# A change to a kernel

A Trainium2 kernel in raw Bass. Each change is traced through the code before it is run; then its result is given, and at the end why.

## The inputs

From the reference program:

~~~python
D_MODEL = 1024
BATCH = 1
SEQ = 256
DEPTH = 1
HEAD_DIM = 64
N_HEADS_MOBA = 8
N_HEADS_SB = 8
D_MOBA = N_HEADS_MOBA * HEAD_DIM
D_SB = N_HEADS_SB * HEAD_DIM
MOBA_BLOCK = 256
MOBA_TOP_K = 3
Q_CHUNK = 128
ROPE_THETA = 500000.0
ROPE_DIM = HEAD_DIM // 4
D_FF = 2816
FFN_RES = 0.5
EPS = 1e-6
D_IN = 3 * D_MOBA + 3 * D_SB + 2 * D_MODEL
NEG = -1e30
DEPTH_2 = 2
CHUNK = 64
N_MEM = 256
A_GROUPS = 4
A_GROUP_DIM = 128
A_WIDTH = A_GROUPS * A_GROUP_DIM
A_BLOCK = 128
FOX_HEADS = 8
FOX_HEAD_DIM = 64
FOX_WIDTH = FOX_HEADS * FOX_HEAD_DIM
Q_BLOCK = 128
POOL_WINDOWS = (2, 4, 8, 16)
POOL_GROUP_DIM = 128
POOL_WIDTH = len(POOL_WINDOWS) * POOL_GROUP_DIM
CONV_WIDTH = 512
CONV_K = 3
MIX_WIDTH = 1024
EVEN_IN = 2 * A_WIDTH + 3 * FOX_WIDTH + FOX_HEADS
ODD_IN = POOL_WIDTH + 3 * CONV_WIDTH
XA_HEADS = 4
XA_HEAD_DIM = 128
XA_WIDTH = XA_HEADS * XA_HEAD_DIM
D_FF_2 = -(-(8 * D_MODEL) // (3 * 256)) * 256
N_EVEN = (DEPTH_2 + 1) // 2
N_ODD = DEPTH_2 // 2
def setup_inputs(seed=0):
    out = dict(first_inputs(seed))
    for name, value in second_inputs(seed + 1).items():
        if name != "x":
            out[name + "_2"] = value
    return out
def setup_inputs(seed=0):
    import zlib
    import numpy as np
    out = dict(_drawn_inputs(seed))
    spreads = {}
    factors = {'b_gate': 8.0,
     'g_xa_2': 8.0,
     'g_mem_2': 5.558,
     'xa_gq_2': 8.0,
     'xa_gk_2': 8.0,
     'e_g_qn_2': 5.912,
     'e_g_kn_2': 5.207,
     'o_s_pool_2': 2.95}
    for name, (base, spread) in spreads.items():
        noise = np.random.default_rng([zlib.crc32(name.encode()), seed]).standard_normal(out[name].shape)
        drawn = base * np.exp(spread * noise) if base else spread * noise
        out[name] = __import__('jax').numpy.asarray(drawn.astype(out[name].dtype))
    for name, factor in factors.items():
        out[name] = (out[name] * factor).astype(out[name].dtype)
    return out
~~~

## The kernel

This version passes the check below. Parts that the changes do not touch are left out, as marked.

~~~python
from contextlib import ExitStack
import numpy as np
import concourse.bass as bass
from concourse import mybir
from concourse.alu_op_type import AluOpType as ALU
# ... lines 6 to 11 stand in the diff
T = 256
NT = T // P
D = 1024
KT = D // P
FF = 2816
FC = 256
NFC = FF // FC
NEG = -1e30
EPS = 1e-6
ROPE_HALF = 8
POOL_WINDOWS = (2, 4, 8, 16)
UNIT = 1024
NRAW = 3
NSPLIT = 6
WARM_UP = (8, 2)
LEAD = 4
STREAM = [("ffn0", 66), ("w_in", 40), ("branch_sb", 4), ("branch_moba", 4), ("w_out", 8),
          ("ffn1", 66), ("mem_k0", 4), ("mem_v0", 4), ("e_in", 20), ("mem_k1", 4), ("mem_v1", 4), ("e_out", 8),
          ("xq0", 4), ("xo0", 4), ("ffn2", 66), ("o_in", 16), ("o_out", 8), ("xq1", 4), ("xo1", 4), ("ffn3", 66)]
FIRST = {}
TOTAL = 0
# ... lines 33 to 86 left out
def two_block_kernel(nc, d, out):
    ctx = ExitStack()
    with ctx:
        def sb(name, shape, dt=F32):
            return ctx.enter_context(nc.sbuf_tensor("sb_" + name, shape, dt))
        def sem(name):
            return ctx.enter_context(nc.semaphore(name))
# ... lines 94 to 97 left out
        aTh = sb("aTh", [P, KT, T], F32R)
        aTl = sb("aTl", [P, KT, T], F32R)
        yTh = sb("yTh", [P, KT, T], F32R)
        yTl = sb("yTl", [P, KT, T], F32R)
        hTh = sb("hTh", [P, 2, T], F32R)
        hTl = sb("hTl", [P, 2, T], F32R)
# ... lines 104 to 109 left out
        scores = sb("scores", [P, 2, 384])
        probs = sb("probs", [P, 4, 512])
        probsT = sb("probsT", [P, 2, 512])
# ... lines 113 to 121 left out
        ws_raw = probs[:, 0, :].rearrange("p (g s) -> p g s", g=4)
# ... lines 123 to 139 left out
        logf = sb("logf", [P, NT, 8])
        logt = sb("logt", [P, NT, 8])
        pos_i = sb("pos_i", [P, NT], I32)
        pos_f = sb("pos_f", [P, NT])
        invf = sb("invf", [P, ROPE_HALF])
        ang = sb("ang", [P, NT, ROPE_HALF])
        turn = sb("turn", [P, NT, ROPE_HALF])
        turn_h = sb("turn_h", [P, NT, ROPE_HALF], F32R)
        turn_l = sb("turn_l", [P, NT, ROPE_HALF])
        turn_p = sb("turn_p", [P, NT, ROPE_HALF])
        sin_t = sb("sin_t", [P, NT, ROPE_HALF])
        cos_t = sb("cos_t", [P, NT, ROPE_HALF])
        zf = z[:, :, :, :].rearrange("p t m c -> p (t m c)")
        gf = gates[:, :, :].rearrange("p t c -> p (t c)")
        final_gain = zf[:, 0:D]
        gvB = z[:, 1, 5, :]
        mem_x = gf[:, 0:NT * D].rearrange("p (t c) -> p t c", t=NT)
        kTm = [gf[:, D * l:D * l + D].rearrange("p (h t) -> p h t", h=4) for l in range(2)]
        memT = gf[:, NT * D:].rearrange("p (k t) -> p k t", k=KT)
        band = gf[:, NT * D:NT * D + 4 * 384].rearrange("p (g t) -> p g t", g=4)
# ... lines 160 to 165 stand in the diff
        rope = shared[:, 1536:2048].rearrange("p (j h c) -> p j h c", j=4, h=16)
        aug = shared[:, :].rearrange("p (m t h c) -> p m t h c", m=2, t=NT, h=8)
        kz = [probs[:, 0:2, :], shared[:, 0:1024].rearrange("p (t c) -> p t c", t=NT)]
        vm = [vm0[:, :, :], shared[:, 1024:2048].rearrange("p (t c) -> p t c", t=NT)]
        qkf = qkT[:, :, :, :].rearrange("p m h t -> p (m h t)")
        augT = qkf[:, :].rearrange("p (m h t) -> p m h t", m=2, h=8)
        qTx = qkT[:, 0, :, :]
        poolT = qkT[:, 0, :, :]
        convT = qkT[:, 1, :, :]
        xgT = qkf[:, 2 * 1024:2 * 1024 + 4 * 258].rearrange("p (b t) -> p b t", b=4)
        bank = [ctx.enter_context(nc.psum_tensor(f"bank{i}", [P, 512], F32)) for i in range(8)]
        def kview(ap):
            return ap.rearrange("(k p) n -> p k n", p=P)
        ffn_w = [tuple(kview(d[n][l]) for n in names) for names, l in (
            (("ffn1_w_gate", "ffn1_w_up", "ffn1_w_down"), 0),
            (("ffn2_w_gate", "ffn2_w_up", "ffn2_w_down"), 0),
            (("w_gate_2", "w_up_2", "w_down_2"), 0),
            (("w_gate_2", "w_up_2", "w_down_2"), 1))]
        ffn_alpha = [0.5, 0.5, 1.0, 1.0]
        FFN_NORM = [0, 2, 5, 8]
# ... lines 186 to 189 left out
                     6: (7, COL["g_mix_2"] + 8), 7: (8, COL["g_xa_2"] + 8), 8: (9, COL["g_ffn_2"] + 8)}
        MEM1_FILL = 4
        AFTER_OUT = (2, 4, 5, 7, 8)
        loaded = [sem(f"loaded{i}") for i in range(NRAW)]
        high_done = sem("high_done")
        low_done = sem("low_done")
        units_used = sem("units_used")
        x_loaded = [sem(f"x_loaded{i}") for i in range(3)]
        first_loaded = sem("first_loaded")
        first_high = sem("first_high")
        first_low = sem("first_low")
        x_ready = sem("x_ready")
        x_pre = sem("x_pre")
        xt_psum = sem("xt_psum")
        a_high = sem("a_high")
        a_low = sem("a_low")
        ssq_done = sem("ssq_done")
        rstd_ready = sem("rstd_ready")
        silu_done = sem("silu_done")
        h_ready = sem("h_ready")
# ... lines 210 to 215 stand in the diff
        rows_set = sem("rows_set")
        gain_in = sem("gain_in")
        vecs_psum = sem("vecs_psum")
        m0_high = sem("m0_high")
        m0_low = sem("m0_low")
        km_psum = sem("km_psum")
        km_evac = [sem("km_evac_a"), sem("km_evac_d")]
        sb_gated = sem("sb_gated")
        vecs_ready = sem("vecs_ready")
        const_set = sem("const_set")
        pos_in = sem("pos_in")
        ang_ready = sem("ang_ready")
        cos_arg = sem("cos_arg")
        rope_tab = sem("rope_tab")
        rope_done = sem("rope_done")
        bias_in = sem("bias_in")
        small_in = sem("small_in")
        ws_in = sem("ws_in")
        ws_psum = sem("ws_psum")
        ws_copied = sem("ws_copied")
# ... lines 236 to 323 left out
        def head_cols(h):
            return slice(64 * h, 64 * h + 64)
        xv = d["x"][0].rearrange("(t p) c -> p t c", p=P)
        block = ctx.enter_context(nc.Block())
        @block.sync
        def _(sp):
            def free_raw(u, c=0):
                if u >= NRAW:
                    sp.wait_ge(low_done, u - NRAW + 1 + 6 * c)
            def load_square(u, w, k0, n0):
                free_raw(u)
                for j in range(2):
                    sp.dma_start(raw[:, u % NRAW, 512 * j:512 * j + 512],
                                 w[:, k0 + j, n0:n0 + 512]).then_inc(loaded[u % NRAW], 16)
            def load_chunk(u, w, n0, kts=KT):
                for i in range(kts // 2):
                    load_square(u + i, w, 2 * i, n0)
            def load_quarters(u, w):
                for i, (kq, h) in enumerate(QUARTERS):
                    free_raw(u + i)
                    for j in range(2):
# ... lines 345 to 354 stand in the diff
                free_raw(u, c)
                for j in range(2):
                    sp.dma_start(raw[:, u % NRAW, 512 * j:512 * j + 512],
                                 ffn_w[f][2][:, bass.ds(k, 1), 512 * j:512 * j + 512])\
                      .then_inc(loaded[u % NRAW], 16)
            def load_ffn(f):
                u = FIRST[f"ffn{f}"]
                for i in range(4):
                    if f == 0 and i == 0:
                        load_first_unit()
                    else:
# ... lines 366 to 376 stand in the diff
                for k in range(2):
                    for g in range(2):
                        sp.dma_start(raw[:, 0, 512 * k + FC * g:512 * k + FC * g + FC], ffn_w[0][g][:, k, 0:FC])\
                          .then_inc(first_loaded if k == 0 else loaded[0], 16)
            sp.dma_start(x[:, :, 0:T], xv[:, :, 0:T]).then_inc(x_loaded[0], 16)
            load_ffn(0)
            w_in, w_sb, w_mo = kview(d["w_in"][0]), kview(d["w_branch_sb"][0]), kview(d["w_branch_moba"][0])
            w_o = kview(d["w_out"][0])
            for m, n0 in enumerate(W_IN_COLS):
                load_chunk(FIRST["w_in"] + 4 * m, w_in, n0)
            for n in range(2):
                load_chunk(FIRST["branch_sb"] + 2 * n, w_sb, 512 * n, 4)
            for i, (n, g) in enumerate(OUT_MOBA):
                load_square(FIRST["branch_moba"] + i, w_mo, 2 * g, 512 * n)
            for i, (n, g) in enumerate(OUT_8):
                load_square(FIRST["w_out"] + i, w_o, 2 * g, 512 * n)
            load_ffn(1)
            e_in, e_out = kview(d["e_w_in_2"][0]), kview(d["e_w_out_2"][0])
            wkv = [kview(d["xa_wkv_2"][l]) for l in range(2)]
            wq = [kview(d["xa_wq_2"][l]) for l in range(2)]
            wo = [kview(d["xa_wo_2"][l]) for l in range(2)]
            load_chunk(FIRST["mem_k0"], wkv[0], 0)
# ... lines 399 to 419 left out
            for n in range(2):
                for t in range(NT):
                    sp.wait_ge(x_ready, 32 + 2 * n + t + 1)
                    sp.dma_start(ov[:, t, 512 * n:512 * n + 512], x[:, t, 512 * n:512 * n + 512])\
                      .then_inc(stored, 16)
            sp.wait_ge(stored, 64)
        @block.gpsimd
        def _(pool):
# ... lines 428 to 476 left out
            for _ in range(2):
                link(pool.tensor_scalar(turn[:], ang[:], float(1.0 / (2.0 * np.pi)), MAGIC, ALU.mult, ALU.add))
                link(pool.tensor_scalar(turn[:], turn[:], MAGIC, None, ALU.subtract))
                link(pool.tensor_copy(turn_h[:], turn[:]))
                link(pool.tensor_tensor(turn_l[:], turn[:], turn_h[:].bitcast(F32), ALU.subtract))
                for part in two_pi_parts():
                    for n_part in (turn_h[:].bitcast(F32), turn_l[:]):
                        link(pool.tensor_scalar(turn_p[:], n_part, part, None, ALU.mult))
                        link(pool.tensor_tensor(ang[:], ang[:], turn_p[:], ALU.subtract))
# ... lines 486 to 522 left out
        def _(act):
# ... lines 524 to 528 left out
            def copy(dst, src, scale=1.0):
                return act.activation(dst, src, ACT.Copy, scale=scale)
            def split(u, c=0):
                u = u + LEAD
                if isinstance(c, int):
                    u, c = u + 6 * c, 0
                    if u >= TOTAL:
                        return
                act.wait_ge(loaded[u % NRAW], 32 * (u // NRAW + 1) + 64 * c)
                if u >= NSPLIT:
                    act.wait_ge(units_used, u - NSPLIT + 1 + 6 * c)
                copy(wh[:, u % NSPLIT, :], raw[:, u % NRAW, :]).then_inc(high_done, 1)
# ... lines 541 to 543 left out
            def xt_high_pair(norm, g):
                col = NORM_FILL[norm][1]
                act.wait_ge(xt_psum, 4 * norm + g + 1)
                for j in range(2):
                    copy(aTh[:, 2 * g + j, :], bank[6 + g % 2][:, T * j:T * j + T],
                         vecs[:, col + 2 * g + j:col + 2 * g + j + 1]).then_inc(a_high, 1)
            def xt_high(norm, half):
                for g in (2 * half, 2 * half + 1):
                    xt_high_pair(norm, g)
            squares = [0]
            def junk_free():
                if squares[0]:
                    act.wait_ge(ssq_done, squares[0])
            def token_ssq(stat, src):
                for t in range(NT):
                    junk_free()
                    squares[0] += 1
                    act.activation(junk[:], src[:, t, :], ACT.Square,
                                   accum_out=ssq[:, 2 * stat + t:2 * stat + t + 1]).then_inc(ssq_done, 1)
            def rs(stat, t):
                return rstd[:, 2 * stat + t:2 * stat + t + 1]
            def rstd_known(stat):
                act.wait_ge(rstd_ready, RSTD_ORDER[stat] + 1)
            def load_tables(number):
                act.add_instruction(mybir.InstLoadActFuncSet(name=nc.get_next_instruction_name(), act_func_set_id=number))
            def ffn(f, tail=None):
                u, norm = FIRST[f"ffn{f}"], FFN_NORM[f]
                def silu_step(c, first_bank=0):
# ... lines 572 to 588 stand in the diff
                        split(u - 1)
                    xt_high(norm, 1)
                split(u)
                token_ssq(norm, x)
                load_tables(SILU_SET)
                split(u + 1)
                rstd_known(norm)
# ... lines 596 to 605 stand in the diff
            act.dma_start(ident[:], d["c_ident"]).then_inc(ident_in, 16)
            act.dma_start(gain_rows, d["ffn1_norm"][0].rearrange("(k p) -> k p", p=P)).then_inc(gain_in, 16)
            act.dma_start(x[:, :, T:512], xv[:, :, T:512]).then_inc(x_loaded[1], 16)
            load_tables(SILU_SET)
            act.wait_ge(vecs_psum, 1)
            copy(vecs[:, 0:KT], bank[2][:, 0:KT]).then_inc(vecs_ready, 1)
            act.wait_ge(vecs_ready, 1)
            xt_high_pair(0, 0)
            act.wait_ge(first_loaded, 32)
            copy(wh[:, 0, 0:512], raw[:, 0, 0:512]).then_inc(first_high, 1)
            act.wait_ge(loaded[0], 32)
            copy(wh[:, 0, 512:UNIT], raw[:, 0, 512:UNIT]).then_inc(high_done, 1)
            xt_high_pair(0, 1)
            splits(1 - LEAD, 2)
            xt_high(0, 1)
            split(3 - LEAD)
            def rest_of_vecs():
                act.wait_ge(vecs_psum, 2)
                copy(vecs[:, KT:NCOL], bank[7][:, KT:NCOL]).then_inc(vecs_ready, 1)
                act.wait_ge(vecs_ready, 2)
            ffn(0, rest_of_vecs)
# ... lines 627 to 637 left out
            copy(wsT[:, :, :], bank[4][:, :]).then_inc(ws_copied, 1)
            splits(u0 + 1, 3)
            rstd_known(1)
            def qt_evac(at, k, scale):
                act.wait_ge(at.qt_psum, 2 * k + 1)
                copy(qkT[:, k, 0:2, :], bank[6][:, :], scale).then_inc(at.qt_evac_a, 1)
            for m in range(6):
# ... lines 645 to 659 left out
                copy(z[:, 0, m, :], bank[W_IN_BANKS[m]][:, :], rs(1, 0)).then_inc(mix_evac_a, 1)
            def scores_step(at, heads, i):
                kind, _ = heads[i]
                act.wait_ge(at.s_read, i + 1)
                if kind == "sb":
                    s = soft[:, i % 2, :]
                    link(act.activation(s, scores[:, i % 2, :], ACT.Abs))
# ... lines 667 to 671 left out
                for t, (a, b) in enumerate(((0, P), (P, 3 * P))):
                    ins = act.activation(probs[:, i % 4, a:b], scores[:, i % 2, a:b], ACT.Exp,
                                         bias=rneg[:, i % 2, t:t + 1], accum_out=rsum[:, i % 2, t:t + 1])
                ins.then_inc(at.sm_exp, 1)
            def stick_step(at, heads, i):
# ... lines 677 to 681 left out
                act.activation(probs[:, i % 4, 0:384], scores[:, i % 2, :], ACT.Exp).then_inc(at.sb_probs, 1)
            def pt_step(at, i, width, src=bank[6]):
# ... lines 684 to 686 left out
                copy(probsT[:, i % 2, 0:width], src[:, 0:width]).then_inc(at.pt_evac, 1)
            def y_step(at, i, kt0):
# ... lines 689 to 692 left out
                copy(yTh[:, kt0 + j, :], bank[7][:, T * (j % 2):T * (j % 2) + T]).then_inc(at.y_high, 1)
# ... lines 694 to 715 left out
            def merged_high(half):
                for g in (2 * half, 2 * half + 1):
                    act.wait_ge(mgt_psum, g + 1)
                    copy(yTh[:, 2 * g:2 * g + 2, :], bank[MERGED_BANKS[g]][:, :]).then_inc(mgt_high, 1)
# ... lines 720 to 723 left out
            def memory_high():
                for g in (0, 2):
                    act.wait_ge(mt_psum, g + 1)
                    copy(memT[:, 2 * g:2 * g + 2, :], bank[MEM_BANKS[g]][:, :]).then_inc(mt_evac[0], 1)
                for k in range(KT):
                    act.wait_ge(mt_evac[k // 2 % 2], k // 4 + 1)
                    col = COL["g_mem_2"] + k
                    copy(yTh[:, k, :], memT[:, k, :], vecs[:, col:col + 1]).then_inc(m0_high, 1)
# ... lines 732 to 736 left out
            def evac(n_units, bank_, stat, dst, done, func=ACT.Copy, tiles=(0,)):
                act.wait_ge(units_used, n_units)
                for t in tiles:
                    ins = act.activation(dst[:, t, :], bank[bank_ + t][:, :], func, scale=rs(stat, t))
                ins.then_inc(done, 1)
            head_squares_n = [0]
            def head_squares(src, done, dst=junk[:]):
                for sem_, n in done:
                    act.wait_ge(sem_, n)
# ... lines 746 to 749 left out
                act.activation(dst.rearrange("p (t c) -> p t c", t=NT), src, ACT.Square).then_inc(sq_done, 1)
            def km_high(l):
                act.wait_ge(km_psum, 2 * l + 1)
                copy(kTm[l][:, 0:2, :], bank[6][:, :], vecs[:, COL["xa_gk_2"] + l:COL["xa_gk_2"] + l + 1])\
# ... lines 754 to 758 left out
            copy(wf_hl[:, :, 0:8], wf[:, :, :]).then_inc(wf_high, 1)
# ... lines 760 to 788 left out
            def aug_evac(m, g, gain):
                act.wait_ge(fox_at.qt_psum, 4 * m + g + 1)
                copy(augT[0:66, m, 2 * g:2 * g + 2, :], bank[6][0:66, :], vecs[0:66, gain:gain + 1])\
# ... lines 792 to 803 left out
            def memory_high_1(i):
                act.wait_ge(units_used, u0 + 17 + i)
                for k in (2 * i, 2 * i + 1):
                    col = COL["g_mem_2"] + KT + k
                    copy(aTh[:, k, :], memT[:, k, :], vecs[:, col:col + 1]).then_inc(a_high, 1)
# ... lines 809 to 814 left out
            for g in range(2):
                act.wait_ge(ya_psum, g + 1)
                copy(yTh[:, 2 * g:2 * g + 2, :], bank[6 + g][:, :]).then_inc(ya_high, 1)
# ... lines 818 to 828 left out
            def cross(l):
# ... lines 830 to 836 left out
                for h in range(2):
                    act.wait_ge(units_used, u + 3 + h)
                    c = slice(256 * h, 256 * h + 256)
                    copy(z[:, 0, 0, c], bank[4 - 4 * h][:, 0:256], rs(norm, 0)).then_inc(even_evac_a, 1)
                    head_squares(z[:, :, 0, c], ((even_evac_a, 6 + 2 * l + h), (even_evac_d, 4 + 2 * l + h)), junk[:, 0:512])
                    act.wait_ge(at.qt_psum, 2 * l + h + 1)
                    copy(qTx[:, 2 * h:2 * h + 2, :], bank[6 + h][:, :], vecs[:, COL["xa_gq_2"] + l:COL["xa_gq_2"] + l + 1])\
                        .then_inc(at.qt_evac_a, 1)
                for i in range(7):
# ... lines 846 to 849 left out
                    if i < 4:
                        act.wait_ge(at.s_read, 4 * l + i + 1)
                        for t in range(NT):
                            ins = act.activation(probs[:, i, T * t:T * t + T], bank[2 + i][:, T * t:T * t + T],
# ... lines 854 to 857 left out
                    if 3 <= i:
                        act.wait_ge(at.pv_psum, 4 * l + i - 2)
                        copy(yTh[:, i - 3, :], bank[XA_Y_BANKS[(i - 3) % 2]][:, 0:T]).then_inc(at.y_high, 1)
# ... lines 861 to 873 left out
            copy(poolT[:, 0:2, :], bank[4][:, :]).then_inc(pool_evac[0], 1)
            splits(u0 + 6, 2)
            for g in range(4):
                act.wait_ge(yc_psum, g // 2 + 1)
                copy(yTh[:, g, :], bank[6 + g // 2][:, T * (g % 2):T * (g % 2) + T],
# ... lines 879 to 884 left out
            copy(xgT[:, 0:2, 2:258], bank[4][:, :]).then_inc(xgt_evac[0], 1)
# ... lines 886 to 888 left out
            for g in range(2):
                act.wait_ge(yd_ready, g + 1)
                copy(yTh[:, 4 + 2 * g:6 + 2 * g, :], convT[:, 2 * g:2 * g + 2, :]).then_inc(yd_high, 1)
# ... lines 892 to 895 left out
        def _(dve):
# ... lines 897 to 903 left out
            def split(u, c=0):
                u = u + LEAD
                if isinstance(c, int):
                    u, c = u + 6 * c, 0
                    if u >= TOTAL:
                        return
                dve.wait_ge(high_done, u + 1 + 6 * c)
                dve.tensor_tensor(wl[:, u % NSPLIT, :], raw[:, u % NRAW, :],
                                  wh[:, u % NSPLIT, :].bitcast(F32), ALU.subtract).then_inc(low_done, 1)
# ... lines 913 to 915 left out
            def xt_low_pair(norm, g):
                fill, col = NORM_FILL[norm]
                dve.wait_ge(a_high, 8 * fill + 2 * g + 2)
                for j in range(2):
                    k = 2 * g + j
                    dve.scalar_tensor_tensor(aTl[:, k, :], bank[6 + g % 2][:, T * j:T * j + T],
                                             vecs[:, col + k:col + k + 1], aTh[:, k, :].bitcast(F32),
                                             ALU.mult, ALU.subtract).then_inc(a_low, 1)
# ... lines 924 to 926 left out
            def hand_over(alpha, banks, ready, done, norm, last_units):
# ... lines 928 to 932 left out
                for half in range(2):
                    if half == 0 and ready[0] == ready[1]:
                        sem_, n = ready[0]
                        dve.wait_ge(sem_, n)
# ... lines 937 to 939 left out
                    else:
                        for t in range(NT):
                            sem_, n = ready[2 * half + t]
                            dve.wait_ge(sem_, n)
                            update(half, t, 0, 512).then_inc(done, 1)
                    if left:
                        split(left.pop(0))
                    if norm is not None:
                        xt_low(norm, half)
                for u in left:
                    split(u)
            def hand_over_units(first, n_first, n_second, banks, norm, n_left=1):
                a, b = (units_used, FIRST[first] + n_first), (units_used, FIRST[first] + n_second)
                hand_over(1.0, banks, [a, a, b, b], x_ready, norm,
                          range(FIRST[first] + n_second - n_left, FIRST[first] + n_second))
            def ffn(f, done, norm_after, tail=None):
                u, norm = FIRST[f"ffn{f}"], FFN_NORM[f]
                def mul_step(c, first_bank=0):
                    for t in range(NT):
                        dve.wait_ge(silu_done, 2 * NFC * f + t + 1 + 2 * c)
                        dve.scalar_tensor_tensor(hid[:, t, :], bank[first_bank + t][:, FC:2 * FC], rs(norm, t),
                                                 silu[:, t, :], ALU.mult, ALU.mult).then_inc(h_ready, 1)
# ... lines 962 to 981 stand in the diff
                hand_over(ffn_alpha[f], [2, 4], [(acc_done, 3 * f + 1), (acc_done, 3 * f + 2), (acc_done, 3 * f + 3),
                                                 (units_used, u + 66)], done, norm_after, [u + 65])
            dve.wait_ge(vecs_ready, 1)
            xt_low_pair(0, 0)
            dve.wait_ge(first_high, 1)
            dve.tensor_tensor(wl[:, 0, 0:512], raw[:, 0, 0:512], wh[:, 0, 0:512].bitcast(F32), ALU.subtract)\
               .then_inc(first_low, 1)
            dve.wait_ge(high_done, 1)
            dve.tensor_tensor(wl[:, 0, 512:UNIT], raw[:, 0, 512:UNIT], wh[:, 0, 512:UNIT].bitcast(F32), ALU.subtract)\
               .then_inc(low_done, 1)
            xt_low_pair(0, 1)
            splits(1 - LEAD, 2)
            xt_low(0, 1)
            split(3 - LEAD)
            def rest_of_vecs():
                dve.wait_ge(vecs_ready, 2)
                col = COL["e_g_qn_2"]
                link(dve.tensor_scalar(vecs[0:64, col:col + 1], vecs[0:64, col:col + 1], 0.125, None, ALU.mult))
            ffn(0, x_ready, 1, rest_of_vecs)
            u0 = FIRST["w_in"]
            dve.wait_ge(rstd_ready, RSTD_ORDER[1] + 1)
            dve.wait_ge(consts_in, 48)
            def evac(n_units, bank_, stat, dst, done):
                dve.wait_ge(units_used, n_units)
                dve.tensor_scalar(dst[:, 1, :], bank[bank_ + 1][:, :], rs(stat, 1), None, ALU.mult).then_inc(done, 1)
# ... lines 1007 to 1010 left out
            def rotate():
# ... lines 1012 to 1014 left out
                for t in range(NT):
# ... lines 1016 to 1023 left out
                    dve.tensor_tensor(x1, rope[:, 0], rope[:, 1], ALU.subtract)
# ... lines 1025 to 1044 left out
            def scores_step(at, heads, i):
# ... lines 1046 to 1055 left out
                s = scores[:, i % 2, :]
# ... lines 1057 to 1063 left out
            def weights_step(at, heads, i):
                kind, _ = heads[i]
                n_sb = sum(k == "sb" for k, _ in heads)
                if kind == "sb":
                    s, q = scores[:, i % 2, :], sp_sum
# ... lines 1069 to 1074 left out
                    dve.tensor_tensor(s, s, csum[:, :], ALU.subtract).then_inc(at.arg_done, 1)
# ... lines 1076 to 1078 left out
                for t, (a, b) in enumerate(((0, P), (P, 384))):
                    ins = dve.tensor_scalar(probs[:, i % 4, a:b], probs[:, i % 4, a:b], rinv[:, i % 2, t:t + 1], None, ALU.mult)
                ins.then_inc(at.sm_probs, 1)
            def y_step(at, i, kt0):
# ... lines 1083 to 1086 left out
                dve.tensor_tensor(yTl[:, kt0 + j, :], bank[7][:, T * (j % 2):T * (j % 2) + T],
                                  yTh[:, kt0 + j, :].bitcast(F32), ALU.subtract).then_inc(at.y_low, 1)
# ... lines 1089 to 1128 left out
            def merged_low(half):
                for g in (2 * half, 2 * half + 1):
                    dve.wait_ge(mgt_high, g + 1)
                    dve.tensor_tensor(yTl[:, 2 * g:2 * g + 2, :], bank[MERGED_BANKS[g]][:, :],
                                      yTh[:, 2 * g:2 * g + 2, :].bitcast(F32), ALU.subtract).then_inc(mgt_low, 1)
# ... lines 1134 to 1142 left out
            def memory_low():
# ... lines 1144 to 1147 left out
                for k in range(KT):
                    dve.wait_ge(m0_high, k + 1)
                    col = COL["g_mem_2"] + k
                    dve.scalar_tensor_tensor(yTl[:, k, :], memT[:, k, :], vecs[:, col:col + 1],
                                             yTh[:, k, :].bitcast(F32), ALU.mult, ALU.subtract).then_inc(m0_low, 1)
# ... lines 1153 to 1168 left out
            def head_scale(n, slot, heads, src, dst):
# ... lines 1170 to 1173 left out
                for t in range(NT):
                    ins = dve.tensor_tensor(dst[:, t], s[:, t], r[:, t, :].unsqueeze(2).broadcast_to([P, heads, w]), ALU.mult)
# ... lines 1176 to 1184 left out
            dve.tensor_tensor(wf_hl[:, :, 8:16], wf[:, :, :], wf_hl[:, :, 0:8].bitcast(F32), ALU.subtract).then_inc(wf_low, 1)
# ... lines 1186 to 1213 left out
            dve.scalar_tensor_tensor(logf[:, :, :], logf[:, :, :], 0.0, logt[:, :, :], ALU.min, ALU.subtract).then_inc(f_ready, 1)
# ... lines 1215 to 1243 left out
            def memory_low_1(i):
                for k in (2 * i, 2 * i + 1):
                    col = COL["g_mem_2"] + KT + k
                    dve.wait_ge(a_high, 8 * MEM1_FILL + k + 1)
                    dve.scalar_tensor_tensor(aTl[:, k, :], memT[:, k, :], vecs[:, col:col + 1],
                                             aTh[:, k, :].bitcast(F32), ALU.mult, ALU.subtract).then_inc(a_low, 1)
# ... lines 1250 to 1266 left out
            for g in range(2):
                dve.wait_ge(ya_high, g + 1)
                dve.tensor_tensor(yTl[:, 2 * g:2 * g + 2, :], bank[6 + g][:, :], yTh[:, 2 * g:2 * g + 2, :].bitcast(F32),
                                  ALU.subtract).then_inc(ya_low, 1)
# ... lines 1271 to 1286 left out
            def cross(l):
# ... lines 1288 to 1299 left out
                for i in range(7):
# ... lines 1301 to 1310 left out
                    if 1 <= i < 5:
# ... lines 1312 to 1314 left out
                        for t in range(NT):
                            p = probs[:, j, T * t:T * t + T]
# ... lines 1317 to 1320 left out
                    for j in {4: (0, 1), 5: (2,), 6: (3,)}.get(i, ()):
                        dve.wait_ge(at.y_high, 4 * l + j + 1)
                        dve.tensor_tensor(yTl[:, j, :], bank[XA_Y_BANKS[j % 2]][:, 0:T], yTh[:, j, :].bitcast(F32),
                                          ALU.subtract).then_inc(at.y_low, 1)
# ... lines 1325 to 1338 left out
            for g in range(4):
                dve.wait_ge(yc_high, 2 * (g // 2) + 2)
                dve.scalar_tensor_tensor(yTl[:, g, :], bank[6 + g // 2][:, T * (g % 2):T * (g % 2) + T],
                                         vecs[:, COL["o_s_pool_2"] + g:COL["o_s_pool_2"] + g + 1],
                                         yTh[:, g, :].bitcast(F32), ALU.mult, ALU.subtract).then_inc(yc_low, 1)
# ... lines 1344 to 1369 left out
            for g in range(2):
                dve.wait_ge(yd_high, g + 1)
                dve.tensor_tensor(yTl[:, 4 + 2 * g:6 + 2 * g, :], convT[:, 2 * g:2 * g + 2, :],
                                  yTh[:, 4 + 2 * g:6 + 2 * g, :].bitcast(F32), ALU.subtract).then_inc(yd_low, 1)
# ... lines 1374 to 1378 left out
        def _(pe):
            def tok(t):
                return slice(P * t, P * t + P)
            def products(dst, lh, ll, w_hi, w_lo, start, stop):
                pe.matmul(dst, lh, w_hi, start=start, stop=False)
                pe.matmul(dst, lh, w_lo, start=False, stop=False)
                return pe.matmul(dst, ll, w_hi, start=False, stop=stop)
            def square(u, k0, lh, ll, banks, start, stop, c=0, halfway=None):
                pe.wait_ge(low_done, u + 1 + 6 * c)
                order = [(j, t) for j in range(2) for t in range(NT)]
                for j, t in order:
                    if (j, t) == (1, 0) and halfway is not None:
# ... lines 1391 to 1395 left out
            def first_unit():
                for k in range(2):
# ... lines 1398 to 1402 left out
                    for t in range(NT):
                        pe.matmul(bank[FFN_FIRST_BANK[0] + t][:, :], aTh[:, k, tok(t)], wh[:, 0, w], start=k == 0, stop=False)
                    for t in range(NT):
                        pe.matmul(bank[FFN_FIRST_BANK[0] + t][:, :], aTl[:, k, tok(t)], wh[:, 0, w], start=False, stop=False)
                    pe.wait_ge(first_low if k == 0 else low_done, 1)
                    for t in range(NT):
                        ins = pe.matmul(bank[FFN_FIRST_BANK[0] + t][:, :], aTh[:, k, tok(t)], wl[:, 0, w], start=False, stop=False)
                ins.then_inc(units_used, 1)
            def chunk(u, banks, ready=None, lh=aTh, ll=aTl, before=None, begun=0):
                for i in range(begun, 4):
                    if before is not None and i in before:
                        before[i]()
                    second = None
                    if ready is not None:
                        sem_, n = ready
                        if i == 0:
                            pe.wait_ge(sem_, n + 1)
                            second = lambda: pe.wait_ge(sem_, n + 2)
                        else:
                            pe.wait_ge(sem_, n + 2 * i + 2)
                    square(u + i, 2 * i, lh, ll, banks, i == 0, i == 3, halfway=second)
            def transposes(dst, tiles):
                for j in range(2):
                    for t in range(NT):
                        ins = pe.transpose(dst[:, T * j + P * t:T * j + P * t + P], tiles(j, t), ident[:])
# ... lines 1428 to 1445 left out
            def ffn(f, norm_after, middle=None, late=None):
                u, norm = FIRST[f"ffn{f}"], FFN_NORM[f]
                acc = [[bank[2 + 2 * n + t] for n in range(2)] for t in range(NT)]
                def transpose_hidden(c):
                    for t in range(NT):
                        pe.wait_ge(h_ready, 2 * NFC * f + t + 1 + 2 * c)
                        for j in range(2):
                            ins = pe.transpose(bank[6][:, T * j + P * t:T * j + P * t + P], hid[:, t, tok(j)], ident[:])
                    ins.then_inc(ht_psum, 1)
                def down(u_slot, k, n, t, start, stop, high, low):
                    w = slice(512 * n, 512 * n + 512)
                    return products(acc[t][n][:, :], high[:, k, tok(t)], low[:, k, tok(t)],
                                    wh[:, u_slot % NSPLIT, w], wl[:, u_slot % NSPLIT, w], start, stop)
                def gate_up(c, halfway=None):
                    for i in range(4):
                        if i == 2 and halfway is not None:
                            halfway()
                        square(u + 4 + i, 2 * i, aTh, aTl, 0, i == 0, i == 3, c)
                def down_unit(c, k, start=False):
                    pe.wait_ge(low_done, u + 9 + k + 6 * c)
                    for n in range(2):
                        for t in range(NT):
                            ins = down(u + 8 + k, k, n, t, start, False, hTh, hTl)
                    ins.then_inc(units_used, 1)
                if f == 0:
                    first_unit()
                chunk(u, FFN_FIRST_BANK[f], a_ready(norm), before={1: lambda: xt_half(norm, 1)}, begun=1 if f == 0 else 0)
                gate_up(0, lambda: transpose_hidden(0))
# ... lines 1474 to 1486 stand in the diff
                down_unit(c, 0)
                transpose_hidden(c + 1)
                if middle is not None:
                    middle()
                down_unit(c, 1)
                pe.wait_ge(ht_low, NFC * f + NFC)
                if late is not None:
                    late()
                pe.wait_ge(low_done, u + 66)
                for n in range(2):
                    for t in range(NT):
                        if n == 1 and t == 1 and norm_after is not None:
                            xt_half(norm_after, 0)
                        for k in range(2):
                            ins = down(u + 64 + k, k, n, t, False, k == 1, aTh[:, 6:8, :], aTl[:, 6:8, :])
                            if n == 1 and t == 1:
                                ins.then_inc(units_used, 1)
                        if n == 0 or t == 0:
                            ins.then_inc(acc_done, 1)
            def out_unit(name, order, i, banks, lh=yTh, ll=yTl, k0=0, halfway=None):
                n, g = order[i]
                last = max(pair for _, pair in order)
# ... lines 1509 to 1542 left out
            chunk(u0, 0, a_ready(1), before={1: lambda: xt_half(1, 1), 2: spatial_weights})
            chunk(u0 + 4, 2)
            pe.wait_ge(ws_copied, 1)
            chunk(u0 + 8, 4, before={2: lambda: qt(mix_at, 0, 0, lambda: evacuated(1))})
            chunk(u0 + 12, 0, before={2: lambda: qt(mix_at, 1, 1, lambda: evacuated(2))})
            chunk(u0 + 16, 2)
            evacuated(3)
            chunk(u0 + 20, 4, before={2: lambda: qt(mix_at, 2, 3, lambda: pe.wait_ge(rope_done, 1)),
# ... lines 1551 to 1558 left out
            def scores(at, heads, members):
# ... lines 1560 to 1567 left out
            def transpose_probs(at, heads, i):
# ... lines 1569 to 1575 left out
                for j in range(3):
                    ins = pe.transpose(bank[6][:, tok(j)], probs[:, i % 4, tok(j)], ident[:])
                ins.then_inc(at.pt_psum, 1)
            def outputs(at, heads, j, values):
# ... lines 1580 to 1584 left out
                for i in (2 * j, 2 * j + 1):
                    kind, h = heads[i]
                    r = slice(64 * (h % 2), 64 * (h % 2) + 64)
                    members.append((r, values(kind), head_cols(h), probsT[:, i % 2, :]))
# ... lines 1589 to 1593 left out
            def head_steps(at, heads, i, values, in_pairs=True):
                n = len(heads)
                if in_pairs and i < n and i % 2 == 0:
                    scores(at, heads, (i, i + 1))
                if not in_pairs and i < n:
                    scores(at, heads, (i,))
# ... lines 1600 to 1604 left out
            for i in range(20):
                if i < 16:
# ... lines 1607 to 1613 left out
                    square(u0 + 24 + i, 2 * (i % 4), aTh, aTl, W_IN_BANKS[m], i % 4 == 0, i % 4 == 3)
# ... lines 1615 to 1661 left out
            chunk(mk, 0, (m0_low, 0), yTh, yTl)
            pe.wait_ge(x_pre, 2)
            chunk(mk + 4, 2, None, yTh, yTl, before={1: lambda: xt_half(3, 0), 2: lambda: xt_half(3, 1)})
# ... lines 1665 to 1667 left out
            chunk(u0, 4, a_ready(3))
            pe.wait_ge(wf_low, 1)
            for k in range(KT):
                w = wf_hl_flat[:, 16 * k:16 * k + P]
                pe.matmul(bank[6][:, 0:T], w, aTh[:, k, :], start=k == 0, stop=False)
                ins = pe.matmul(bank[6][:, 0:T], w, aTl[:, k, :], start=False, stop=k == KT - 1)
            ins.then_inc(f_psum, 1)
            def forget_sum():
                pe.wait_ge(f_copied, 1)
                for t in range(NT):
                    dst = bank[6][:, T + 8 * t:T + 8 * t + 8]
                    pe.matmul(dst, fT[:, tok(t)], ident[0:16, 0:8], start=True, stop=False)
                    ins = pe.matmul(dst, fT[:, tok(t)], ident[0:16, 8:16], start=False, stop=True)
# ... lines 1681 to 1712 left out
            chunk(u0 + 4, 0, before={1: forget_sum, 2: km_first})
            pe.wait_ge(memv_evac_a, 1)
            pe.wait_ge(memv_evac_d, 1)
            chunk(u0 + 8, 2, before={2: cumulate})
            even_evacuated(1, 1)
            chunk(u0 + 12, 4, before={1: lambda: aug_t(0, (0, 1)), 2: lambda: aug_t(0, (2, 3)),
                                      3: lambda: aug_t(1, (0, 1))})
            even_evacuated(2, 2)
            chunk(u0 + 16, 0, before={0: lambda: aug_t(1, (2, 3)), 2: spatial})
            for i in range(12):
                if i == 0:
# ... lines 1724 to 1726 left out
                    scores(fox_at, FOX_HEADS, (0,))
# ... lines 1728 to 1730 left out
                if i < 4:
                    pe.wait_ge(a_low, 8 * MEM1_FILL + 2 * i + 2)
                    square(FIRST["mem_k1"] + i, 2 * i, aTh, aTl, 2, i == 0, i == 3)
                elif i < 8:
                    if i == 4:
                        even_evacuated(5, 3)
                    square(FIRST["mem_v1"] + i - 4, 2 * (i - 4), aTh, aTl, 0, i == 4, i == 7)
# ... lines 1738 to 1760 left out
            def cross(l):
# ... lines 1762 to 1766 left out
                for i, (kq, h) in enumerate(QUARTERS):
# ... lines 1768 to 1770 left out
                    for k in range(4):
# ... lines 1772 to 1776 left out
                        for t in range(NT):
                            ins = products(bank[4 - 4 * h + t][:, 0:256], aTh[:, 4 * kq + k, tok(t)], aTl[:, 4 * kq + k, tok(t)],
# ... lines 1779 to 1781 left out
                for i in range(7):
# ... lines 1783 to 1793 left out
                    if 2 <= i < 6:
# ... lines 1795 to 1798 left out
                        for k in range(2):
                            for t in range(NT):
                                ins = pe.transpose(bank[XA_T_BANKS[j % 2]][:, T * k + P * t:T * k + P * t + P],
                                                   probs[:, j, T * t + P * k:T * t + P * k + P], ident[:])
                        ins.then_inc(at.pt_psum, 1)
                    if 3 <= i:
# ... lines 1805 to 1808 left out
                        for k in range(2):
                            ins = pe.matmul(bank[XA_Y_BANKS[j % 2]][:, 0:T], vm[l][:, k, tok(j)], probsT[:, j % 2, T * k:T * k + T],
# ... lines 1811 to 1847 left out
            chunk(u0, 0, a_ready(6), before={1: lambda: xt_half(6, 1)})
            chunk(u0 + 4, 2, before={1: pool, 3: pool_maps})
            chunk(u0 + 8, 0)
            odd_evacuated(2)
            chunk(u0 + 12, 2, before={2: gated_input})
# ... lines 1853 to 1885 left out
~~~

## The check

Each version is built for the chip and then run in the instruction-level simulator with its race detector on. The run must end, and the outputs must be finite and agree with the reference within bounds. A version can fail by a data race, a semaphore race, a deadlock, NaN or inf, wrong values, a read of memory that it has not written, or a refusal by the build. The simulator fills memory that was never written with NaN and refuses most reads of bytes that still belong to an earlier tile. The race detector takes semaphore waits and drains, with what follows from them, as order. Queue order serves between TensorE's matmuls and transposes, except in the row-tile case below; on another engine it does not order a compute instruction's write after an earlier compute instruction's read, whatever the distance. It also counts as data races, when nothing orders them, two engines on one PSUM bank and 32-partition quadrant, reads included; two matmuls from different row tiles of one tiling mode into one bank and quadrant; and two Pool instructions in which different Q7 cores both read or both write the same 16 partitions, the cores being counted from each operand's start partition. A wait on an engine's compute instruction covers its earlier compute instructions. Most reads of SBUF or PSUM bytes last written under another tensor's name are refused, padding included.

## Change 1, to the kernel above

~~~diff
--- before.py
+++ after.py
@@ -6,6 +6,7 @@
 F32 = mybir.dt.float32
 F32R = mybir.dt.float32r
 I32 = mybir.dt.int32
+U16 = mybir.dt.uint16
 ACT = mybir.ActivationFunctionType
 AX = mybir.AxisListType
 P = 128
@@ -160,6 +161,11 @@
         wpool = gf[:, NT * D + 4 * 384:].rearrange("p (g d) -> p g d", g=4)
         gain_rows = scores[0:KT, 0, 0:P]
         hid = scores[:, :, 0:FC]
+        hid_halves = scores[:, :, :].bitcast(U16).rearrange("p t (c h) -> p h t c", h=2)[:, :, :, 0:FC]
+        planes = probs[:, 2, :].bitcast(U16)
+        planesT = probs[:, 3, :].bitcast(U16)
+        hT = probsT[:, 0, :].rearrange("p (k t) -> p k t", k=2)
+        hT_halves = probsT[:, 0, :].bitcast(U16).rearrange("p (k t r h) -> p h k t r", k=2, t=NT, h=2)
         soft = shared[:, 0:768].rearrange("p (s c) -> p s c", s=2)
         csum = shared[:, 768:1152]
         sp_sum = shared[:, 1152:1536]
@@ -210,6 +216,9 @@
         ht_psum = sem("ht_psum")
         ht_high = sem("ht_high")
         ht_low = sem("ht_low")
+        planes_done = sem("planes_done")
+        planes_turned = sem("planes_turned")
+        hT_joined = sem("hT_joined")
         acc_done = sem("acc_done")
         consts_in = sem("consts_in")
         rows_in = sem("rows_in")
@@ -345,10 +354,13 @@
                         dst = raw[:, (u + i) % NRAW, 512 * j:512 * j + 512].rearrange("p (k n) -> p k n", k=2)
                         k0 = 4 * kq + 2 * j
                         sp.dma_start(dst, w[:, k0:k0 + 2, 256 * h:256 * h + 256]).then_inc(loaded[(u + i) % NRAW], 16)
-            def load_gate_up(u, f, i, chunk, c=0):
+            def load_gate_up(u, f, i, chunk, c=0, between=None):
                 free_raw(u, c)
                 dst = raw[:, u % NRAW, :].rearrange("p (k g n) -> p g k n", k=2, g=2)
                 for g in range(2):
+                    if g == 1 and between is not None:
+                        sem_, n = between
+                        sp.wait_ge(sem_, n)
                     sp.dma_start(dst[:, g], ffn_w[f][g][:, 2 * i:2 * i + 2, bass.ds(FC * chunk, FC)])\
                       .then_inc(loaded[u % NRAW], 16)
             def load_down(u, f, k, c=0):
@@ -366,11 +378,23 @@
                         load_gate_up(u + i, f, i, 0)
                     if f == 0 and i == 1:
                         sp.dma_start(x[:, :, 512:D], xv[:, :, 512:D]).then_inc(x_loaded[2], 16)
-                with sp.Fori(0, NFC - 1, 1) as c:
+                def turn_hidden():
+                    sp.dma_start_transpose(planesT.rearrange("p (b r) -> p b r", r=P), planes).then_inc(planes_turned, 16)
+                def load_pass(c, turn=None):
                     for i in range(4):
-                        load_gate_up(u + 4 + i, f, i, c + 1, c)
+                        if i == 2 and turn is not None:
+                            load_gate_up(u + 4 + i, f, i, c + 1, c, (planes_done, (NFC - 2) * f + turn))
+                            turn_hidden()
+                        else:
+                            load_gate_up(u + 4 + i, f, i, c + 1, c)
                     for k in range(2):
                         load_down(u + 8 + k, f, 2 * c + k, c)
+                load_pass(0)
+                load_pass(1)
+                with sp.Fori(2, NFC - 1, 1) as c:
+                    load_pass(c, c - 1)
+                sp.wait_ge(planes_done, (NFC - 2) * (f + 1))
+                turn_hidden()
                 for k in range(2):
                     load_down(u + 64 + k, f, 2 * (NFC - 1) + k)
             def load_first_unit():
@@ -572,17 +596,31 @@
                     for t in range(NT):
                         act.activation(silu[:, t, :], bank[first_bank + t][:, 0:FC], ACT.Silu, scale=rs(norm, t))\
                            .then_inc(silu_done, 1)
-                def ht_step(c, dst):
-                    act.wait_ge(ht_psum, NFC * f + c + 1)
+                def ht_step(n, dst):
+                    act.wait_ge(ht_psum, 2 * f + n)
                     copy(dst, bank[6][:, :]).then_inc(ht_high, 1)
-                def body(c, dst):
-                    for i in range(4):
+                def planes_step(c):
+                    act.wait_ge(h_ready, 2 * NFC * f + 2 + 2 * c)
+                    act.wait_ge(planes_turned, 16 * ((NFC - 2) * f - 1) + 16 * c)
+                    for h in range(2):
+                        ins = copy(planes.rearrange("p (h t c) -> p h t c", h=2, t=NT)[:, h], hid_halves[:, h])
+                    ins.then_inc(planes_done, 1)
+                def turned_step(c):
+                    act.wait_ge(hT_joined, (NFC - 2) * f + c)
+                    copy(hTh[:, :, :], hT).then_inc(ht_high, 1)
+                def body(c, turned, tail_chunk=False):
+                    for i in range(2):
+                        split(u + 4 + i, c)
+                    if turned:
+                        turned_step(c)
+                    for i in range(2, 4):
                         split(u + 4 + i, c)
                     act.wait_ge(units_used, u + 8 + 6 * c)
                     silu_step(c + 1)
+                    if not tail_chunk:
+                        planes_step(c + 1)
                     for i in range(2):
                         split(u + 8 + i, c)
-                    ht_step(c + 1, dst)
                 if f > 0:
                     xt_high(norm, 0)
                     if f > 1:
@@ -596,10 +634,12 @@
                 act.wait_ge(units_used, u + 4)
                 silu_step(0, FFN_FIRST_BANK[f])
                 splits(u + 2, 2)
-                ht_step(0, hTh[:, :, :])
-                with act.Fori(0, NFC - 2, 1) as c:
-                    body(c, hTh[:, :, :])
-                body(NFC - 2, aTh[:, 6:8, :])
+                ht_step(1, hTh[:, :, :])
+                body(0, False)
+                with act.Fori(1, NFC - 2, 1) as c:
+                    body(c, True)
+                body(NFC - 2, True, True)
+                ht_step(2, aTh[:, 6:8, :])
                 if tail is not None:
                     tail()
                 splits(u + 64, 2)
@@ -962,20 +1002,36 @@
                 def ht_step(c, low, high):
                     dve.wait_ge(ht_high, NFC * f + c + 1)
                     dve.tensor_tensor(low, bank[6][:, :], high.bitcast(F32), ALU.subtract).then_inc(ht_low, 1)
-                def body(c, low, high):
-                    for i in range(4):
-                        split(u + 4 + i, c)
+                def join_step(c):
+                    dve.wait_ge(planes_turned, 16 * (NFC - 2) * f + 16 * c)
+                    turned = planesT.rearrange("p (h t k r) -> p h k t r", h=2, t=NT, k=2)
+                    for h in range(2):
+                        ins = dve.tensor_copy(hT_halves[:, h], turned[:, h])
+                    ins.then_inc(hT_joined, 1)
+                def turned_step(c):
+                    dve.wait_ge(ht_high, NFC * f + c + 1)
+                    dve.tensor_tensor(hTl[:, :, :], hT, hTh[:, :, :].bitcast(F32), ALU.subtract).then_inc(ht_low, 1)
+                def body(c, turned):
+                    split(u + 4, c)
+                    if turned:
+                        join_step(c)
+                    split(u + 5, c)
+                    split(u + 6, c)
+                    if turned:
+                        turned_step(c)
+                    split(u + 7, c)
                     mul_step(c + 1)
                     for i in range(2):
                         split(u + 8 + i, c)
-                    ht_step(c + 1, low, high)
                 splits(u, 2)
                 mul_step(0, FFN_FIRST_BANK[f])
                 splits(u + 2, 2)
                 ht_step(0, hTl[:, :, :], hTh[:, :, :])
-                with dve.Fori(0, NFC - 2, 1) as c:
-                    body(c, hTl[:, :, :], hTh[:, :, :])
-                body(NFC - 2, aTl[:, 6:8, :], aTh[:, 6:8, :])
+                body(0, False)
+                with dve.Fori(1, NFC - 2, 1) as c:
+                    body(c, True)
+                body(NFC - 2, True)
+                ht_step(NFC - 1, aTl[:, 6:8, :], aTh[:, 6:8, :])
                 if tail is not None:
                     tail()
                 split(u + 64)
@@ -1474,13 +1530,11 @@
                 pe.wait_ge(ht_low, NFC * f + 1)
                 down_unit(0, 0, True)
                 down_unit(0, 1)
-                transpose_hidden(1)
                 with pe.Fori(1, NFC - 2, 1) as c:
                     gate_up(c)
                     pe.wait_ge(ht_low, NFC * f + 1 + c)
                     for k in range(2):
                         down_unit(c, k)
-                    transpose_hidden(c + 1)
                 c = NFC - 2
                 gate_up(c)
                 pe.wait_ge(ht_low, NFC * f + 1 + c)
~~~

### Trace

**Step 1. The hunks in order.**
- Aliases: `U16`; `hid_halves` over `scores`; `planes` and `planesT` over `probs[:, 2]` and `probs[:, 3]`; `hT` and `hT_halves` over `probsT[:, 0]`.
- Semaphores: `planes_done`, `planes_turned`, `hT_joined`.
- SP `load_gate_up`: optional wait between its two DMAs, after `free_raw`.
- SP `load_ffn`: passes 0 and 1 static, loop over 2..9 with `turn_hidden()` after unit i=2, one more turn after the loop.
- ACT: `planes_step`, `turned_step`, new `body`; `ht_step` counts `2 * f + n`.
- DVE: `join_step`, `turned_step`, new `body`, last chunk's `ht_step` moved after it.
- PE: `transpose_hidden(1)` and `transpose_hidden(c + 1)` removed; chunks 0 and 10 keep the PE route.

**Step 2. Views.** `scores` is [P, 2, 384] fp32, 768 halves per t. `(c h)` with h=2 gives c=384, cut to 256, so `hid_halves[:, h]` is [P, 2, 256] with step 2. `planes` holds 512 words, or 1024 halves, equal to h·t·c = 2·2·256. The transpose writes `planesT` as 8 blocks of 128, and block b holds source columns 128b..128b+127. Since b = 4h + 2t + k, the `join_step` view `(h t k r)` agrees. `hT_halves` is `(k t r h)`, 2·2·128·2 = 1024, and reassembles words in the order of `hT`. A uint16 passes through an fp32 engine exactly, being below 2^24. Each alias keeps its tensor's name, and the bytes are written in full before they are read. The layout is consistent.

**Step 3. Legality of the transpose.** Source and destination are SBUF, the partition count is 128 and elements are 2 bytes. It is issued from SP, an HWDGE queue, and only SP issues these turns, so there is no second transposing stream in the printed lines. The Trainium skill lists 2-byte types with bf16 and fp16 as the examples; whether the builder takes uint16 is not shown. No refusal follows from the printed lines.

**Step 4. Counts on PE's side.** `ht_psum` rises once per `transpose_hidden`, now for chunks 0 and 10, so 2 per FFN. ACT waits `2 * f + 1` and `2 * f + 2`, which match. `ht_high` and `ht_low` still rise 11 times per FFN: chunk 0, `turned_step` for 1..9, chunk 10. PE's `NFC * f + 1 + c` matches. `planes_step` runs for chunks 1..9, that is nine times, matching `(NFC - 2) * f`. SP turns 1..8 in passes 2..9, then turn 9. Totals agree; order remains to be tested.

**Step 5. Producer side for f=0, u=0.** Body(0) on ACT splits units 8, 9, 10, 11 (`u = u + LEAD`, LEAD 4), runs `silu_step(1)`, then `planes_step(1)`. That waits `h_ready` for chunk 1 and `planes_turned >= 16 * (0 - 1) + 16 * 1` = 0, which is met. It then splits units 12 and 13. So `planes_done` = 1 arrives without needing the turn. Can `mul_step(2)` overwrite `hid` too early? It waits on `silu_done` of chunk 2, which ACT issues after `planes_step(1)`, and a wait on a compute instruction covers the engine's earlier compute instructions. That is ordered.

**Step 6. `hTh` reuse.** `turned_step(1)` on ACT would overwrite `hTh` while PE may be reading chunk 0. Just before it ACT splits unit 15, with `act.wait_ge(units_used, u - NSPLIT + 1 + 6 * c)` = 15 - 6 + 1 = 10. Units 0..9 are then used, including chunk 0's down units 8 and 9. That hazard closes there.

**Step 7. When can SP issue turn 1?** Turn 1 belongs to `load_pass(2, 1)`, at i=2. The call is `load_gate_up(u + 6, f, 2, 3, 2, (planes_done, 1))`, loading unit 6 + 12 = 18. Its first line is `free_raw(u, c)`, which is `sp.wait_ge(low_done, u - NRAW + 1 + 6 * c)` = 6 - 3 + 1 + 12 = 16. Only after that come the first gate/up DMA, the wait on `planes_done`, the second DMA and `turn_hidden()`. So the turn needs `low_done` at 16, meaning units 0..15 have been split by DVE. Slot 18 % 3 = 0 is also unit 15's slot, so the number is what the raw buffer demands.

**Step 8. What has DVE split when it first waits for turn 1?** The low splits come in this order for f=0:
- before `ffn`: unit 0, `splits(1 - LEAD, 2)` for 1 and 2, `split(3 - LEAD)` for 3;
- in `ffn`: `splits(u, 2)` for 4 and 5, `splits(u + 2, 2)` for 6 and 7;
- `body(0, False)`: 8, 9, 10, 11, then `mul_step(1)`, then 12 and 13;
- loop trip c=1, `body(c, True)`: `split(u + 4, c)` is 4 + 4 + 6 = unit 14, so `low_done` = 15.

The next line is `join_step(c)`, whose `dve.wait_ge(planes_turned, 16 * (NFC - 2) * f + 16 * c)` asks for 16. Unit 15 is `split(u + 5, c)`, which stands after `join_step`.

**Step 9. Is there any other way out?** Could `low_done` reach 16 otherwise? The printed increments are one per unit in `split` plus unit 0's second half; its first half goes to `first_low`. PE's `pe.wait_ge(low_done, u + 1 ...)` confirms the one-per-unit count. Could `planes_turned` rise otherwise? Its only increment is in `turn_hidden`, and the first call is the one of Step 7, since passes 0 and 1 carry no turn. SP is one in-order stream, so it cannot skip `free_raw`. The cycle is closed: SP waits for `low_done` 16, DVE would supply it only after `planes_turned` 16, and that needs SP.

**Step 10. A middle trip and the end, for the general form.** For chunk n, SP wants `low_done >= u + 10 + 6n`, while DVE at `join_step(n)` has reached `u + 9 + 6n`. The gap is one unit at every n in 1..8. Turn 9 stands after the loop, ahead of the last down loads; pass 9's last free wait, for unit u + 63, is `u + 61`, unit u + 60 split. DVE at `join_step(9)` does not exist in the loop but in `body(NFC - 2, True)`, having split unit u + 62, so turn 9 alone would be reachable. The loop's first trip already stops everything.

**Step 11. Weighing.** The cycle does not depend on timing: it lies in two in-order queues and fixed thresholds. Before it, chunk 0's path is the PE path with intact counts, and `planes_step(1)` is ordered, so no earlier race shows in the printed lines. The remaining doubt is a builder refusal of the uint16 transpose, which is possible but unsupported. The forecast is a hang in the first FFN, with DVE at `join_step(1)`, SP at unit 18's `free_raw`, and ACT and PE stopping behind them.

Verdict before the run: it deadlocks (chance of passing: 3 in 100).

### Result

The version failed with a data race.

~~~text
PsumBankConflict: PSUM bank conflict (core 0): PE WRITE(bank0) and the earlier Activation READ(bank0) both use PSUM bank 0, partitions 0-31, and nothing orders them: the earlier instruction is Activation instruction #31 and engine PE is only synchronized with Activation instructions through #29.
Prior Instruction I-1313 : ACT Activation wait:S[units_used]>=8 out=[dt.float32@sb_junk_set:[[1024, 128], [1, 256]]] in=[dt.float32@bank0_set:[[512, 128], [1, 256]], 0, dt.float32@sb_rstd_set:[[24, 128], [1, 1]], 0] func=ActivationFunctionType.Silu  update:S[silu_done]++1
Current Instruction I-4659 :  PE Matmult wait:S[low_done]>=R[PE_tmp_4656] out=[dt.float32@bank0_set:[[512, 128], [1, 512]]] in=[dt.float32r@sb_wh_set+4096:[[6144, 128], [1, 512]], dt.float32r@sb_aTh_set:[[2048, 128], [1, 128]]] start_tensor_calc=True stop_tensor_calc=False tile_size=(128, 128) tile_position=(0, 0) 
~~~

## Trying a fix

Activation #31, `I-1313`, waits for `units_used` 8 and reads bank 0: the first Silu of `silu_step(1)` in FFN 0. `I-4659` is PE's first matmul of `gate_up(1)` in the loop; PE knows ACT only through #29. Formerly `transpose_hidden(1)` and `transpose_hidden(c + 1)` waited on `h_ready`, hence on both Silu reads and both DVE multiplies. Removing them left banks 0 and 1 without that order, also before `gate_up(NFC - 2)`. PE needs `h_ready` at `2 * NFC * f + 2 + 2 * c` before each overwrite; waiting there keeps the earlier down products free. The race stopped the run ahead of the cycle in Steps 7 to 10, which is real: `join_step(c)` must follow DVE's split of `u + 5`, which supplies the missing `low_done` count.

~~~diff
--- before.py
+++ after.py
@@ -1014,7 +1014,7 @@
                 def body(c, turned):
                     split(u + 4, c)
+                    split(u + 5, c)
                     if turned:
                         join_step(c)
-                    split(u + 5, c)
                     split(u + 6, c)
                     if turned:
@@ -1532,4 +1532,5 @@
                 down_unit(0, 1)
                 with pe.Fori(1, NFC - 2, 1) as c:
+                    pe.wait_ge(h_ready, 2 * NFC * f + 2 + 2 * c)
                     gate_up(c)
                     pe.wait_ge(ht_low, NFC * f + 1 + c)
@@ -1537,4 +1538,5 @@
                         down_unit(c, k)
                 c = NFC - 2
+                pe.wait_ge(h_ready, 2 * NFC * f + 2 + 2 * c)
                 gate_up(c)
                 pe.wait_ge(ht_low, NFC * f + 1 + c)
~~~

The new PE wait needs only `mul_step(c)`, fed by the preceding `gate_up`, so it closes the bank race without a cycle. For turn 1, DVE now reaches `low_done` 16 before joining, exactly SP's threshold; later turns advance both by six. ACT splits unit 15 before its own joined wait. Counts stay unchanged. Remaining risks are the uint16 transpose and aliases live in left-out lines, neither reached by the failed run. A pass is more likely than not. Chance of passing: 77 in 100.

The patched version passed the check.

The run confirms that the three hunks together pass; the patched version was not run on a chip. No run tested the `join_step(c)` hunk alone, so that cycle rests on the count. The waits cure the race. Given up: the join ahead of DVE's split of `u + 5`. "later turns advance both by six" fails for turn 9: SP's last free wait there is `u + 61`, while DVE has reached `u + 64`.

## Why change 1 failed

The deciding rule is the checker's: two engines on one bank and quadrant need an order, reads included. PE's remaining wait was `low_done` at 11, which needs unit 10 split; ACT splits unit 11 as well before `silu_step(1)`, so that wait covers nothing from the Silu on. The Trainium skill's PSUM page says such a collision raises an error and spoils data, and `start=True` may also overwrite values not yet read. A chip has no order here either; no run shows whether the two accesses would overlap in time there.

For the cycle the rule is that a wait cannot be met by an increment that stands behind it on every path.

The trace in hindsight. Step 4's counts are right, but it stopped short. It treated the removed `transpose_hidden(1)` and `transpose_hidden(c + 1)` as a matter of `ht_psum` counts. Their `pe.wait_ge(h_ready, 2 * NFC * f + t + 1 + 2 * c)` was never followed to what it guarded. Setting the `low_done` wait in `square` beside the order of ACT's queue would have shown it.

Step 11's "no earlier race shows in the printed lines" is therefore false, and the verdict, though right that the version fails, named a fault other than the one reported. The race is met at a wait for unit 10, before the cycle at unit 15.

The cycle of Steps 7 to 9 recounts correctly, but it was not run, since the race stopped the check first.

To carry over. When a change removes a PE instruction group, list each wait inside it and ask which PSUM bank that wait kept the next matmul from overwriting; compare the remaining waits with the readers' place on their own queues.
